# A change to a kernel

A Trainium2 kernel in Tile. Each change is traced through the code before it is run; then its result is given, and at the end why.

## The inputs

From the reference program:

~~~python
D_MODEL = 1024
BATCH = 1
SEQ = 1024
DEPTH = 1
HEAD_DIM = 64
N_Q_HEADS = 8
N_KV_HEADS = 2
WINDOW = 128
ATT_BLOCK = 128
N_BUCKETS = 32
MAX_DISTANCE = 128
REC_HEADS = 4
REC_KEY_DIM = 128
REC_VAL_DIM = 128
REC_CHUNK = 64
D_FF = 2816
PLE_DIM = 256
EPS = 1e-6
ATT_Q_W = N_Q_HEADS * HEAD_DIM
ATT_KV_W = N_KV_HEADS * HEAD_DIM
REC_K_W = REC_HEADS * REC_KEY_DIM
REC_V_W = REC_HEADS * REC_VAL_DIM
IN_W = ATT_Q_W + 2 * ATT_KV_W + 2 * REC_K_W + 2 * REC_V_W + 2 * D_MODEL
kernel_name = "hybrid_swa_hgrn2_macaron_block"
_drawn_inputs = setup_inputs
def setup_inputs(seed: int = 0) -> dict:
    key = jax.random.key(seed)
    ks = jax.random.split(key, 24)
    f32 = jnp.float32
    def nrm(k, shape, scale):
        return jax.random.normal(k, shape, f32) * scale
    def gain(k, shape):
        return 1.0 + 0.05 * jax.random.normal(k, shape, f32)
    return {
        "x": nrm(ks[0], (BATCH, SEQ, D_MODEL), 1.0),
        "p": nrm(ks[1], (DEPTH, BATCH, SEQ, PLE_DIM), 1.0),
        "rel_bias": nrm(ks[2], (N_BUCKETS, N_Q_HEADS), 0.5),
        "lb_param": nrm(ks[3], (DEPTH + 1, REC_K_W), 1.0),
        "norm_ffn1": gain(ks[4], (DEPTH, D_MODEL)),
        "w_ffn1_in": nrm(ks[5], (DEPTH, D_MODEL, 2 * D_FF), D_MODEL ** -0.5),
        "w_ffn1_out": nrm(ks[6], (DEPTH, D_FF, D_MODEL), D_FF ** -0.5),
        "norm_mix": gain(ks[7], (DEPTH, D_MODEL)),
        "w_in": nrm(ks[8], (DEPTH, D_MODEL, IN_W), D_MODEL ** -0.5),
        "attn_sinks": nrm(ks[9], (DEPTH, N_Q_HEADS), 1.0),
        "rec_norm": gain(ks[10], (DEPTH, REC_VAL_DIM)),
        "w_att_proj": nrm(ks[11], (DEPTH, ATT_Q_W, D_MODEL), ATT_Q_W ** -0.5),
        "w_rec_proj": nrm(ks[12], (DEPTH, REC_V_W, D_MODEL), REC_V_W ** -0.5),
        "w_out": nrm(ks[13], (DEPTH, D_MODEL, D_MODEL), D_MODEL ** -0.5),
        "norm_ffn2": gain(ks[14], (DEPTH, D_MODEL)),
        "w_ffn2_in": nrm(ks[15], (DEPTH, D_MODEL, 2 * D_FF), D_MODEL ** -0.5),
        "w_ffn2_out": nrm(ks[16], (DEPTH, D_FF, D_MODEL), D_FF ** -0.5),
        "norm_ple": gain(ks[17], (DEPTH, D_MODEL)),
        "w_ple_gate": nrm(ks[18], (DEPTH, D_MODEL, D_MODEL), D_MODEL ** -0.5),
        "w_ple_proj": nrm(ks[19], (DEPTH, PLE_DIM, D_MODEL), PLE_DIM ** -0.5),
        "norm_final": gain(ks[20], (D_MODEL,)),
    }
def setup_inputs(seed=0):
    import zlib
    import numpy as np
    out = dict(_drawn_inputs(seed))
    spreads = {}
    factors = {'norm_ffn1': 2.678,
     'attn_sinks': 8.0,
     'rec_norm': 3.9,
     'norm_ffn2': 3.284,
     'norm_ple': 54.312,
     'rel_bias': 3.733}
    for name, (base, spread) in spreads.items():
        noise = np.random.default_rng([zlib.crc32(name.encode()), seed]).standard_normal(out[name].shape)
        drawn = base * np.exp(spread * noise) if base else spread * noise
        out[name] = __import__('jax').numpy.asarray(drawn.astype(out[name].dtype))
    for name, factor in factors.items():
        out[name] = (out[name] * factor).astype(out[name].dtype)
    return out
~~~

## The kernel

This version passes the check below.

~~~python
from contextlib import ExitStack
import concourse.bass as bass
import concourse.tile as tile
from concourse import bass_utils, mybir
from concourse._compat import with_exitstack
F32 = mybir.dt.float32
F32R = mybir.dt.float32r
I32 = mybir.dt.int32
AF = mybir.ActivationFunctionType
ALU = mybir.AluOpType
AX = mybir.AxisListType
P = 128
T = 1024
HB = 512
D = 1024
DC = D // P
DFF = 2816
FC = DFF // P
PLE = 256
EPS = 1e-6
NEG = -1e30
ATT_SCALE = 64 ** -0.5
C_AQ, C_AK, C_AV, C_RQ, C_RF, C_RI, C_RG, C_GA, C_GB = 0, 512, 640, 768, 1280, 1792, 2304, 2816, 3840
NB = T // P
HALVES = (slice(0, HB), slice(HB, T))
R_FFN1, R_MIX, R_FFN2, R_PLE, R_FINAL, R_LB0, R_LB1, R_REC = 0, 8, 16, 24, 32, 40, 44, 48
N_ROWS = 49
@with_exitstack
def kernel_body(ctx: ExitStack, tc: tile.TileContext, x, p, rel_bias, lb_param, norm_ffn1, w_ffn1_in,
                      w_ffn1_out, norm_mix, w_in, attn_sinks, rec_norm, w_att_proj, w_rec_proj, w_out,
                      norm_ffn2, w_ffn2_in, w_ffn2_out, norm_ple, w_ple_gate, w_ple_proj, norm_final,
                      c_ident, c_onehot, c_negrow, c_levels, out):
    nc = tc.nc
    const = ctx.enter_context(tc.tile_pool(name="const", bufs=1))
    blk_pool = ctx.enter_context(tc.tile_pool(name="blk", bufs=38))
    stage = ctx.enter_context(tc.tile_pool(name="stage", bufs=3))
    scr_pool = ctx.enter_context(tc.tile_pool(name="scr", bufs=5))
    small = ctx.enter_context(tc.tile_pool(name="small", bufs=3))
    psum = ctx.enter_context(tc.tile_pool(name="psum", bufs=8, space=bass.MemoryType.PSUM))
    dram = ctx.enter_context(tc.tile_pool(name="dram", bufs=1, space=bass.MemoryType.DRAM))
    def blk(dt=F32, name="blk"):
        return blk_pool.tile([P, T], dt, name=name, tag="blk")
    def scr(name="scr"):
        return scr_pool.tile([P, HB], F32, name=name, tag="scr")
    def bank():
        return psum.tile([P, HB], F32, name="ps", tag="ps")
    def f32(t):
        return t.bitcast(F32)
    ident = const.tile([P, P], F32, name="ident")
    nc.sync.dma_start(ident, c_ident)
    levels = const.tile([P, 7 * 64], I32, name="levels")
    ones = const.tile([P, 1], F32, name="ones")
    nc.vector.memset(ones, 1.0)
    def split(src, dt_hi, dt_lo, hi_eng=None, lo_eng=None):
        (hi_eng or nc.scalar.copy)(dt_hi, src)
        (lo_eng or nc.vector).tensor_sub(dt_lo, src, f32(dt_hi))
    def load_w(src, kc):
        raw = stage.tile([P, kc * P], F32, name="wraw", tag="wraw")
        if callable(src):
            src(raw)
        else:
            nc.sync.dma_start(raw.rearrange("p (k c) -> p k c", c=P), src)
        hi = stage.tile([P, kc * P], F32R, name="whi", tag="whi")
        lo = stage.tile([P, kc * P], F32R, name="wlo", tag="wlo")
        split(raw, hi, lo)
        return hi, lo
    def passes(w, k, xhi, xlo):
        wh = w[0][:, k * P:(k + 1) * P]
        wl = w[1][:, k * P:(k + 1) * P]
        return (wh, xhi[k]), (wh, xlo[k]), (wl, xhi[k])
    def gemm_steps(w, kc, xhi, xlo, ps):
        for k in range(kc):
            for n, (wk, xk) in enumerate(passes(w, k, xhi, xlo)):
                for b in range(2):
                    nc.tensor.matmul(ps[b], wk, xk[:, HALVES[b]], start=(k == 0 and n == 0),
                                     stop=(k == kc - 1 and n == 2))
            yield
    def gemm(src, kc, xhi, xlo):
        w = load_w(src, kc)
        ps = [bank(), bank()]
        for _ in gemm_steps(w, kc, xhi, xlo, ps):
            pass
        return ps
    def cols(w, c, n=P, k0=0, kc=DC):
        return w[k0 * P:(k0 + kc) * P, c:c + n].rearrange("(k p) c -> p k c", p=P)
    def stats(acc, n_feat, name):
        ps = bank()
        for t in range(NB):
            nc.tensor.matmul(ps[:, t:t + 1], acc[:, t * P:(t + 1) * P], ones, start=True, stop=True)
        v = small.tile([P, NB], F32, name="st_v", tag="st_v")
        nc.vector.tensor_scalar(v, ps[:, 0:NB], 1.0 / n_feat, EPS, ALU.mult, ALU.add)
        s = small.tile([P, NB], F32, name="st_s", tag="st_s")
        nc.scalar.activation(s, v, AF.Sqrt)
        r = small.tile([P, NB], F32, name="st_r", tag="st_r")
        nc.vector.reciprocal(r, s)
        for _ in range(2):
            r2 = small.tile([P, NB], F32, name="st_r2", tag="st_r2")
            nc.vector.tensor_mul(r2, r, r)
            nc.vector.tensor_mul(r2, r2, v)
            nc.vector.tensor_scalar(r2, r2, -0.5, 1.5, ALU.mult, ALU.add)
            rn = small.tile([P, NB], F32, name="st_r", tag="st_r")
            nc.vector.tensor_mul(rn, r, r2)
            r = rn
        return r
    def bcast(r, name):
        rb = blk(name=name)
        for b in range(2):
            ps = bank()
            for t in range(4):
                nc.tensor.transpose(ps[:, t * P:(t + 1) * P], r[:, 4 * b + t:4 * b + t + 1].to_broadcast([P, P]),
                                    ident)
            nc.scalar.copy(rb[:, HALVES[b]], ps)
        return rb
    def add_square(acc, h, c):
        if c == 0:
            nc.scalar.activation(acc, h, AF.Square)
        else:
            for sl in HALVES:
                sq = scr("sq")
                nc.scalar.activation(sq, h[:, sl], AF.Square)
                nc.gpsimd.tensor_add(acc[:, sl], acc[:, sl], sq)
    def prep(h, gcol, name):
        hi = blk(F32R, name + "h")
        lo = blk(F32R, name + "l")
        for sl in HALVES:
            nc.scalar.activation(hi[:, sl], h[:, sl], AF.Copy, scale=gcol)
            nc.vector.scalar_tensor_tensor(lo[:, sl], h[:, sl], gcol, f32(hi)[:, sl], ALU.mult, ALU.subtract)
        return hi, lo
    xcol = []
    for c in range(DC):
        r = blk(name="xcol")
        nc.sync.dma_start(r.rearrange("p (t q) -> p t q", q=P),
                          x[0, :, c * P:(c + 1) * P].rearrange("(t p) q -> p t q", p=P))
        xcol.append(r)
    rows = const.tile([64, P], F32, name="rows")
    for r0, src in ((R_FFN1, norm_ffn1), (R_MIX, norm_mix), (R_FFN2, norm_ffn2), (R_PLE, norm_ple)):
        nc.scalar.dma_start(rows[r0:r0 + DC, :], src.rearrange("o (c q) -> (o c) q", q=P))
    nc.scalar.dma_start(rows[R_FINAL:R_FINAL + DC, :], norm_final.rearrange("(c q) -> c q", q=P))
    nc.scalar.dma_start(rows[R_LB0:R_LB0 + 8, :], lb_param.rearrange("l (c q) -> (l c) q", q=P))
    nc.scalar.dma_start(rows[R_REC:R_REC + 1, :], rec_norm)
    nc.scalar.dma_start(levels, c_levels)
    rel_t = const.tile([32, 8], F32, name="rel_t")
    nc.scalar.dma_start(rel_t, rel_bias)
    onehot = blk(name="onehot")
    nc.scalar.dma_start(onehot[0:32, 0:384], c_onehot)
    nc.scalar.dma_start(onehot[0:8, 384:768], c_negrow)
    sinks = const.tile([P, 8], F32, name="sinks")
    nc.scalar.dma_start(sinks, attn_sinks.to_broadcast([P, 8]))
    ps = bank()
    nc.tensor.transpose(ps[:, 0:N_ROWS], rows[0:N_ROWS, :], ident[0:N_ROWS, 0:N_ROWS])
    pcol = const.tile([P, N_ROWS], F32, name="pcol")
    nc.vector.tensor_copy(pcol, ps[:, 0:N_ROWS])
    def gain(r, c):
        return pcol[:, r + c:r + c + 1]
    hT = []
    acc = blk(name="acc")
    xg = []
    for c in range(DC):
        h = blk(name="hT")
        for b in range(2):
            ps = bank()
            for t in range(4):
                nc.tensor.transpose(ps[:, t * P:(t + 1) * P], xcol[c][:, (4 * b + t) * P:(4 * b + t + 1) * P], ident)
            (nc.vector.tensor_copy if b else nc.scalar.copy)(h[:, HALVES[b]], ps)
        hT.append(h)
        xg.append(prep(h, gain(R_FFN1, c), "xg"))
    for c in range(DC):
        add_square(acc, hT[c], c)
    rstd = bcast(stats(acc, D, "f1"), "rstd")
    ps = bank()
    nc.tensor.matmul(ps[0:8, 0:384], rel_t, onehot[0:32, 0:384], start=True, stop=True)
    relrow = small.tile([8, 384], F32, name="relrow", bufs=1)
    nc.vector.tensor_add(relrow, ps[0:8, 0:384], onehot[0:8, 384:768])
    reld = dram.tile([8, P * 384], F32, name="reld")
    nc.scalar.dma_start(reld.rearrange("h (r k) -> h r k", k=384),
                        relrow.rearrange("h (o k) -> h o k", o=1).to_broadcast([8, P, 384]))
    lbm = small.tile([P, 4], F32, name="lbm", bufs=1)
    nc.vector.tensor_max(lbm, pcol[:, R_LB0:R_LB0 + 4], pcol[:, R_LB1:R_LB1 + 4])
    lbe = small.tile([P, 2, 4], F32, name="lbe", bufs=1)
    for j, r in enumerate((R_LB0, R_LB1)):
        nc.vector.tensor_sub(lbe[:, j, :], pcol[:, r:r + 4], lbm)
    nc.scalar.activation(lbe, lbe, AF.Exp)
    lbs = small.tile([P, 4], F32, name="lbs", bufs=1)
    nc.vector.tensor_add(lbs, lbe[:, 0, :], lbe[:, 1, :])
    nc.vector.reciprocal(lbs, lbs)
    lb = const.tile([P, 4], F32, name="lb")
    nc.vector.tensor_mul(lb, lbe[:, 0, :], lbs)
    lb1 = const.tile([P, 4], F32, name="lb1")
    nc.vector.tensor_scalar(lb1, lb, -1.0, 1.0, ALU.mult, ALU.add)
    GROUPS = (6, 6, 5, 5)
    def swiglu(hT, xg, rstd, w_up, w_down, next_row, after):
        xhi = [a for a, _ in xg]
        xlo = [a for _, a in xg]
        f0 = 0
        nxt = []
        acc = None
        for gi, gn in enumerate(GROUPS):
            ghi, glo = [], []
            for f in range(f0, f0 + gn):
                pg = gemm(cols(w_up, f * P), DC, xhi, xlo)
                pu = gemm(cols(w_up, DFF + f * P), DC, xhi, xlo)
                gh, gl = blk(F32R, "gh"), blk(F32R, "gl")
                for b, sl in enumerate(HALVES):
                    a = scr("a")
                    nc.vector.tensor_mul(a, pg[b], rstd[:, sl])
                    nc.scalar.activation(a, a, AF.Silu)
                    u = scr("u")
                    nc.vector.tensor_mul(u, pu[b], rstd[:, sl])
                    nc.gpsimd.tensor_mul(a, a, u)
                    nc.scalar.copy(gh[:, sl], a)
                    nc.vector.tensor_sub(gl[:, sl], a, f32(gh)[:, sl])
                ghi.append(gh)
                glo.append(gl)
            last = gi == len(GROUPS) - 1
            for c in range(DC):
                ps = gemm(cols(w_down, c * P, P, f0, gn), gn, ghi, glo)
                for b, sl in enumerate(HALVES):
                    nc.vector.scalar_tensor_tensor(hT[c][:, sl], ps[b], 0.5, hT[c][:, sl], ALU.mult, ALU.add)
                if last:
                    if acc is None:
                        acc = blk(name="acc")
                    nxt.append(prep(hT[c], gain(next_row, c), "xg"))
                    add_square(acc, hT[c], c)
                    after(c)
            f0 += gn
        return nxt, acc
    hspill = dram.tile([DC, P, T], F32, name="hspill")
    def spill(c):
        nc.sync.dma_start(hspill[c], hT[c])
    xg, acc = swiglu(hT, xg, rstd, w_ffn1_in[0], w_ffn1_out[0], R_MIX, spill)
    rstd = bcast(stats(acc, D, "mix"), "rstd")
    W = w_in[0]
    xhi = [a for a, _ in xg]
    xlo = [a for _, a in xg]
    tasks = {}
    queue = []
    def proj_task(src, name):
        w = load_w(src, DC)
        ps = [bank(), bank()]
        yield from gemm_steps(w, DC, xhi, xlo, ps)
        o = blk(name=name)
        for b, sl in enumerate(HALVES):
            nc.vector.tensor_mul(o[:, sl], ps[b], rstd[:, sl])
        tasks[name] = o
    def gate_task(j, c):
        w = load_w(cols(W, (C_GA, C_GB)[j] + c * P), DC)
        ps = [bank(), bank()]
        yield from gemm_steps(w, DC, xhi, xlo, ps)
        for b, sl in enumerate(HALVES):
            o = scr("gl")
            nc.vector.tensor_mul(o, ps[b], rstd[:, sl])
            nc.sync.dma_start(gspill[j, c, :, sl], o)
    def pump(n):
        while n and queue:
            try:
                next(queue[0])
                n -= 1
            except StopIteration:
                queue.pop(0)
    def need(name):
        while name not in tasks:
            pump(1)
        return tasks.pop(name)
    def to_tok(src, name):
        o = blk(name=name)
        for b in range(2):
            ps = bank()
            for t in range(4):
                c = 4 * b + t
                nc.tensor.transpose(ps[:, t * P:(t + 1) * P], src[:, c * P:(c + 1) * P], ident)
            nc.scalar.copy(o[:, HALVES[b]], ps)
        return o
    def load_aq(i):
        def load(raw):
            rv = raw.rearrange("p (k j c) -> p k j c", j=2, c=64)
            for j in range(2):
                nc.sync.dma_start(rv[:, :, j, :], cols(W, C_AQ + (4 * j + i) * 64, 64))
        return load
    gspill = dram.tile([2, DC, P, T], F32, name="gspill")
    gates = [gate_task(j, c) for c in range(DC) for j in range(2)]
    def head_tasks(hh):
        return [proj_task(cols(W, c0 + hh * P), f"{n}{hh}")
                for n, c0 in (("ri", C_RI), ("rf", C_RF), ("rq", C_RQ), ("rg", C_RG))]
    queue += [proj_task(cols(W, C_AV), "av"), proj_task(load_aq(0), "aq0"), proj_task(cols(W, C_AK), "ak")]
    queue += [proj_task(load_aq(i), f"aq{i}") for i in range(1, 4)]
    queue += head_tasks(0) + gates[:6]
    for hh in range(1, 4):
        queue += head_tasks(hh)
    queue += gates[6:]
    bias = [blk(name="bias") for _ in range(2)]
    for j in range(2):
        src = bass.AP(reld.tensor, reld.offset + j * 4 * P * 384 + 127, [[383, P], [P * 384, 4], [1, 256]])
        nc.scalar.dma_start(bias[j].rearrange("p (h k) -> p h k", k=256), src)
    avT = need("av")
    aq = {0: need("aq0")}
    av = to_tok(avT, "av")
    ak = need("ak")
    def attention(i, u, q, dst):
        n0 = 2 * u
        s = blk(name="s")
        sv = s.rearrange("p (j n k) -> p j n k", j=2, n=2)
        for j in range(2):
            ps = bank()
            rows_ = slice(64 * j, 64 * j + 64)
            for m in range(2):
                n = n0 + m
                k0 = max(n - 1, 0) * P
                k1 = (n + 1) * P
                off = m * 256 + 256 - (k1 - k0)
                nc.tensor.matmul(ps[:, off:(m + 1) * 256], q[rows_, n * P:(n + 1) * P], ak[rows_, k0:k1],
                                 start=True, stop=True)
            bj = bias[j][:, i * 256:(i + 1) * 256]
            pv = ps.rearrange("p (n k) -> p n k", n=2)
            if n0 == 0:
                nc.vector.memset(sv[:, j, 0, 0:P], NEG)
                nc.vector.scalar_tensor_tensor(sv[:, j, 0, P:], pv[:, 0, P:], ATT_SCALE, bj[:, P:],
                                               ALU.mult, ALU.add)
                nc.vector.scalar_tensor_tensor(sv[:, j, 1, :], pv[:, 1, :], ATT_SCALE, bj, ALU.mult, ALU.add)
            else:
                nc.vector.scalar_tensor_tensor(
                    sv[:, j], pv, ATT_SCALE, bj.rearrange("p (o k) -> p o k", o=1).to_broadcast([P, 2, 256]),
                    ALU.mult, ALU.add)
        sink = sinks[:, i:i + 5:4].rearrange("p (j o) -> p j o", o=1).to_broadcast([P, 2, 2])
        m4 = small.tile([P, 2, 2], F32, name="m4", tag="m4")
        nc.vector.tensor_reduce(m4, sv, AX.X, ALU.max)
        nc.vector.tensor_max(m4, m4, sink)
        d4 = small.tile([P, 2, 2], F32, name="d4", tag="d4")
        nc.vector.tensor_sub(d4, sink, m4)
        nm4 = small.tile([P, 2, 2], F32, name="nm4", tag="nm4")
        nc.vector.tensor_scalar_mul(nm4, m4, -1.0)
        den = small.tile([P, 2, 2], F32, name="den", tag="den")
        for j in range(2):
            for m in range(2):
                nc.scalar.activation(sv[:, j, m, :], sv[:, j, m, :], AF.Exp, bias=nm4[:, j, m:m + 1],
                                     accum_out=den[:, j, m:m + 1])
        nc.scalar.activation(d4, d4, AF.Exp)
        nc.vector.tensor_add(den, den, d4)
        nc.vector.reciprocal(den, den)
        nc.vector.tensor_tensor(
            out=s.rearrange("p (a k) -> p a k", k=256), in0=s.rearrange("p (a k) -> p a k", k=256),
            in1=den.rearrange("p j (n o) -> p (j n) o", o=1).to_broadcast([P, 4, 256]), op=ALU.mult)
        yield
        sts = []
        for j in range(2):
            pt = bank()
            for a in range(4):
                if n0 == 0 and a == 0:
                    continue
                nc.tensor.transpose(pt[:, a * P:(a + 1) * P], s[:, (4 * j + a) * P:(4 * j + a + 1) * P], ident)
            a0 = P if n0 == 0 else 0
            st = scr("pT")
            nc.scalar.copy(st[:, a0:], pt[:, a0:])
            sts.append(st)
        yield
        po = bank()
        for j in range(2):
            st = sts[j]
            for m in range(2):
                n = n0 + m
                ks = [kb for kb in range(2) if n - 1 + kb >= 0]
                for kb in ks:
                    nc.tensor.matmul(po[64 * j:64 * j + 64, m * P:(m + 1) * P],
                                     av[:, (n - 1 + kb) * P + 64 * j:(n - 1 + kb) * P + 64 * j + 64],
                                     st[:, (2 * m + kb) * P:(2 * m + kb + 1) * P],
                                     start=(kb == ks[0]), stop=(kb == 1))
        nc.scalar.copy(dst[:, n0 * P:(n0 + 2) * P], po[:, 0:2 * P])
    def split_blk(src, name):
        hi, lo = blk(F32R, name + "h"), blk(F32R, name + "l")
        for sl in HALVES:
            split(src[:, sl], hi[:, sl], lo[:, sl])
        return hi, lo
    atts = []
    units = []
    outs = []
    for step in range(16 + 2):
        if step < 16:
            i, u = divmod(step, 4)
            if u == 0:
                q = aq.pop(0) if i == 0 else need(f"aq{i}")
                o = blk(name="att")
                outs.append(o)
            units.append(attention(i, u, q, o))
            next(units[step])
            pump(2)
        if 1 <= step <= 16:
            next(units[step - 1])
            pump(2)
        if step >= 2:
            next(units[step - 2], None)
            pump(2)
            if step % 4 == 1:
                atts.append(split_blk(outs[(step - 2) // 4], "as"))
    def pairs(ap, b):
        v = ap.rearrange("p (n x b) -> p n x b", x=2, b=b)
        return v[:, :, 0, :], v[:, :, 1, :]
    def hgrn(hh):
        vT = need(f"ri{hh}")
        f = need(f"rf{hh}")
        q = need(f"rq{hh}")
        rg = need(f"rg{hh}")
        k = blk(name="rk")
        for sl in HALVES:
            nc.scalar.activation(f[:, sl], f[:, sl], AF.Sigmoid)
            nc.vector.tensor_scalar(f[:, sl], f[:, sl], lb1[:, hh:hh + 1], lb[:, hh:hh + 1], ALU.mult, ALU.add)
            nc.vector.tensor_scalar(k[:, sl], f[:, sl], -1.0, 1.0, ALU.mult, ALU.add)
        nc.scalar.activation(rg, rg, AF.Sigmoid)
        yield
        vtok = to_tok(vT, "ri")
        yield
        at = blk(name="at")
        for b in range(2):
            ps = bank()
            for t in range(4):
                cs = slice((4 * b + t) * P, (4 * b + t + 1) * P)
                nc.tensor.matmul(ps[:, t * P:(t + 1) * P], k[:, cs], q[:, cs], start=True, stop=True)
            nc.vector.tensor_tensor(
                out=at[:, HALVES[b]].rearrange("p (c t) -> p c t", t=P), in0=ps.rearrange("p (c t) -> p c t", t=P),
                in1=ident.rearrange("p (o t) -> p o t", o=1).to_broadcast([P, 4, P]), op=ALU.mult)
        yield
        nc.gpsimd.tensor_mul(q, q, f)
        yield
        qs, ks, fl = q, k, f
        for lv in range(7):
            b = 1 << lv
            nb = 64 // b
            ps = bank()
            qu = qs.rearrange("p (c n x b) -> p c n x b", c=NB, x=2, b=b)[:, :, :, 1, :]
            for c in range(NB):
                nc.tensor.matmul(ps[:, c * 64:(c + 1) * 64], ks[:, c * P:(c + 1) * P], qu[:, c],
                                 start=True, stop=True)
            nc.vector.copy_predicated(
                at.rearrange("p (c n x b) -> p c n x b", c=NB, x=2, b=b)[:, :, :, 1, :],
                levels[:, lv * 64:(lv + 1) * 64].rearrange("p (o n b) -> p o n b", o=1, b=b)
                .to_broadcast([P, NB, nb, b]),
                ps.rearrange("p (c n b) -> p c n b", c=NB, b=b))
            n = T // b // 2
            fv = fl[:, 0:2 * n].rearrange("p (n x) -> p n x", x=2)
            fL, fU = fv[:, :, 0:1], fv[:, :, 1:2]
            kl, _ = pairs(ks, b)
            _, qu2 = pairs(qs, b)
            nc.gpsimd.tensor_tensor(out=qu2, in0=qu2, in1=fL.to_broadcast([P, n, b]), op=ALU.mult)
            nc.vector.tensor_tensor(out=kl, in0=kl, in1=fU.to_broadcast([P, n, b]), op=ALU.mult)
            fn = scr("F")
            nc.vector.tensor_tensor(out=fn[:, 0:n].rearrange("p (n x) -> p n x", x=1), in0=fL, in1=fU, op=ALU.mult)
            fl = fn
            yield
        kt = to_tok(ks, "kst")
        yield
        S = blk(name="S")
        dps = [bank(), bank()]
        for c in range(NB - 1):
            cs = slice(c * P, (c + 1) * P)
            d = dps[c // 4][:, (c % 4) * P:(c % 4 + 1) * P]
            nc.tensor.matmul(d, kt[:, cs], vtok[:, cs], start=True, stop=True)
            nx = S[:, (c + 1) * P:(c + 2) * P]
            if c == 0:
                nc.vector.tensor_copy(nx, d)
            else:
                nc.vector.scalar_tensor_tensor(nx, S[:, cs], fl[:, c:c + 1], d, ALU.mult, ALU.add)
        yield
        yield
        o = blk(name="rec")
        for b in range(2):
            ps = bank()
            for t in range(4):
                c = 4 * b + t
                cs = slice(c * P, (c + 1) * P)
                nc.tensor.matmul(ps[:, t * P:(t + 1) * P], vtok[:, cs], at[:, cs], start=True, stop=(c == 0))
                if c:
                    nc.tensor.matmul(ps[:, t * P:(t + 1) * P], S[:, cs], qs[:, cs], start=False, stop=True)
            nc.scalar.copy(o[:, HALVES[b]], ps)
        sq = blk(name="rsq")
        nc.scalar.activation(sq, o, AF.Square)
        yield
        r = stats(sq, P, "rec")
        yield
        rr = bcast(r, "rrstd")
        nc.gpsimd.tensor_mul(rg, rg, rr)
        nc.vector.scalar_tensor_tensor(o, o, gain(R_REC, 0), rg, ALU.mult, ALU.mult)
        recs.append(o)
    recs = []
    for hh in range(4):
        for _ in hgrn(hh):
            pump(2)
    recs = [split_blk(a, "rs") for a in recs]
    while queue:
        pump(1)
    def load_att_proj(c):
        def load(raw):
            for j in range(2):
                nc.sync.dma_start(
                    raw[64 * j:64 * j + 64, :].rearrange("p (k c) -> p k c", c=P),
                    w_att_proj[0, 256 * j:256 * j + 256, c * P:(c + 1) * P].rearrange("(k p) c -> p k c", p=64))
        return load
    def load_gates(c):
        g = []
        for j in range(2):
            t = blk(name="gate")
            nc.sync.dma_start(t, gspill[j, c])
            nc.scalar.activation(t, t, AF.Sigmoid)
            g.append(t)
        return g
    ms = []
    gts = {0: load_gates(0)}
    for c in range(DC):
        if c + 1 < DC:
            gts[c + 1] = load_gates(c + 1)
        ga, gb = gts.pop(c)
        pa = gemm(load_att_proj(c), 4, [a for a, _ in atts], [a for _, a in atts])
        pb = gemm(cols(w_rec_proj[0], c * P, P, 0, 4), 4, [a for a, _ in recs], [a for _, a in recs])
        mh, ml = blk(F32R, "mh"), blk(F32R, "ml")
        for b, sl in enumerate(HALVES):
            nc.vector.tensor_mul(ga[:, sl], pa[b], ga[:, sl])
            nc.vector.tensor_mul(gb[:, sl], pb[b], gb[:, sl])
            nc.gpsimd.tensor_add(ga[:, sl], ga[:, sl], gb[:, sl])
            split(ga[:, sl], mh[:, sl], ml[:, sl])
        ms.append((mh, ml))
    acc = blk(name="acc")
    xg = []
    for c in range(DC):
        h = blk(name="hT")
        nc.sync.dma_start(h, hspill[c])
        ps = gemm(cols(w_out[0], c * P), DC, [a for a, _ in ms], [a for _, a in ms])
        for b, sl in enumerate(HALVES):
            nc.vector.tensor_add(h[:, sl], ps[b], h[:, sl])
        xg.append(prep(h, gain(R_FFN2, c), "xg"))
        add_square(acc, h, c)
        nc.sync.dma_start(hspill[c], h)
    rstd = bcast(stats(acc, D, "f2"), "rstd")
    hT = []
    for c in range(DC):
        h = blk(name="hT")
        nc.sync.dma_start(h, hspill[c])
        hT.append(h)
    xg, acc = swiglu(hT, xg, rstd, w_ffn2_in[0], w_ffn2_out[0], R_PLE, lambda c: None)
    rstd = bcast(stats(acc, D, "ple"), "rstd")
    prow = [blk(name="prow") for _ in range(2)]
    for c in range(2):
        nc.sync.dma_start(prow[c].rearrange("p (t q) -> p t q", q=P),
                          p[0, 0, :, c * P:(c + 1) * P].rearrange("(t p) q -> p t q", p=P))
    xhi = [a for a, _ in xg]
    xlo = [a for _, a in xg]
    pt = []
    orow = []
    acc = blk(name="acc")
    def finish(c, hgs):
        for b in range(2):
            ps = bank()
            for t in range(4):
                nc.tensor.transpose(ps[:, t * P:(t + 1) * P], hgs[b][:, t * P:(t + 1) * P], ident)
                tt = 4 * b + t
                (nc.scalar.copy if t % 2 else nc.vector.tensor_copy)(
                    orow[tt][:, c * P:(c + 1) * P], ps[:, t * P:(t + 1) * P])
    pending = None
    for c in range(DC):
        pg = gemm(cols(w_ple_gate[0], c * P), DC, xhi, xlo)
        if c == 0:
            for j in range(2):
                ph, pl = blk(F32R, "ph"), blk(F32R, "pl")
                for b, sl in enumerate(HALVES):
                    ps = bank()
                    for t in range(4):
                        nc.tensor.transpose(ps[:, t * P:(t + 1) * P],
                                            prow[j][:, (4 * b + t) * P:(4 * b + t + 1) * P], ident)
                    split(ps, ph[:, sl], pl[:, sl])
                pt.append((ph, pl))
            orow = [blk(name="orow") for _ in range(NB)]
        if pending:
            finish(*pending)
        pp = gemm(cols(w_ple_proj[0], c * P, P, 0, 2), 2, [a for a, _ in pt], [a for _, a in pt])
        h = hT[c]
        hgs = []
        for b, sl in enumerate(HALVES):
            g = scr("g")
            nc.vector.tensor_mul(g, pg[b], rstd[:, sl])
            nc.scalar.activation(g, g, AF.Sigmoid)
            nc.vector.tensor_mul(g, pp[b], g)
            nc.gpsimd.tensor_add(h[:, sl], h[:, sl], g)
            if c == 0:
                nc.scalar.activation(acc[:, sl], h[:, sl], AF.Square)
            else:
                sq = scr("sq")
                nc.scalar.activation(sq, h[:, sl], AF.Square)
                nc.gpsimd.tensor_add(acc[:, sl], acc[:, sl], sq)
            hg = scr("hg")
            nc.vector.tensor_scalar_mul(hg, h[:, sl], gain(R_FINAL, c))
            hgs.append(hg)
        pending = (c, hgs)
    finish(*pending)
    r = stats(acc, D, "fin")
    for t in range(NB):
        if t % 2:
            nc.scalar.activation(orow[t], orow[t], AF.Copy, scale=r[:, t:t + 1])
        else:
            nc.vector.tensor_scalar_mul(orow[t], orow[t], r[:, t:t + 1])
        nc.sync.dma_start(out[0, t * P:(t + 1) * P, :], orow[t])
_INS = ['x', 'p', 'rel_bias', 'lb_param', 'norm_ffn1', 'w_ffn1_in', 'w_ffn1_out', 'norm_mix', 'w_in',
        'attn_sinks', 'rec_norm', 'w_att_proj', 'w_rec_proj', 'w_out', 'norm_ffn2', 'w_ffn2_in', 'w_ffn2_out',
        'norm_ple', 'w_ple_gate', 'w_ple_proj', 'norm_final']
def _constants():
    import numpy as np
    ident = np.eye(P, dtype=np.float32)
    dist = 255 - np.arange(384)
    n = np.maximum(dist, 0)
    large = 16 + (np.log(np.maximum(n, 1) / 16) / np.log(128 / 16) * 16).astype(np.int32)
    bucket = np.where(n < 16, n, np.minimum(large, 31))
    valid = (dist >= 0) & (dist < 128)
    onehot = ((np.arange(32)[:, None] == bucket[None, :]) & valid[None, :]).astype(np.float32)
    negrow = np.broadcast_to(np.where(valid, 0.0, NEG).astype(np.float32), (8, 384))
    lev = np.zeros((P, 7, 64), np.int32)
    s = np.arange(P)
    for lv in range(7):
        b = 1 << lv
        u = np.arange(P).reshape(-1, 2, b)[:, 1, :].reshape(-1)
        lev[:, lv, :] = ((s[:, None] // (2 * b)) == (u[None, :] // (2 * b))) & ((s[:, None] // b) % 2 == 0)
    return [("ident", ident), ("onehot", onehot), ("negrow", negrow), ("levels", lev.reshape(P, 7 * 64))]
def kernel(**inputs):
    import numpy as _np
    import concourse.bacc as _bacc
    import concourse.tile as _tile
    from concourse import mybir as _mybir
    from concourse.bass_utils import run_bass_kernel_spmd as _run
    nc = _bacc.Bacc("TRN2", target_bir_lowering=False, num_devices=1)
    arrays, args = {}, []
    for name, a in [(n, inputs[n]) for n in _INS] + _constants():
        a = _np.ascontiguousarray(a)
        arrays[f"in_{name}_dram"] = a
        args.append(nc.dram_tensor(f"in_{name}_dram", a.shape, _mybir.dt.from_np(a.dtype),
                                   kind="ExternalInput").ap())
    args.append(nc.dram_tensor("out_0_dram", (1, T, D), F32, kind="ExternalOutput").ap())
    with _tile.TileContext(nc) as tc:
        kernel_body(tc, *args)
    r = _run(nc, [arrays], core_ids=[0])
    return r.results[0]["out_0_dram"]
~~~

## The check

Each version is built for the chip and then run in the instruction-level simulator with its race detector on. The run must end, and the outputs must be finite and agree with the reference within bounds. A version can fail by a data race, a semaphore race, a deadlock, NaN or inf, wrong values, a read of memory that it has not written, or a refusal by the build. The simulator fills memory that was never written with NaN and refuses most reads of bytes that still belong to an earlier tile. Tile gives a tile its slot at its first write; tiles of one tag take their slots in the order in which the code first writes them, while other ready work may be reordered; a deadlock over slots is found when the kernel is built.

## Change 1, to the kernel above

~~~diff
--- before.py
+++ after.py
@@ -68,12 +68,19 @@
         wh = w[0][:, k * P:(k + 1) * P]
         wl = w[1][:, k * P:(k + 1) * P]
         return (wh, xhi[k]), (wh, xlo[k]), (wl, xhi[k])
+    side = []
+    def side_step():
+        if side:
+            side[0][0] -= 1
+            if side[0][0] == 0:
+                side.pop(0)[1]()
     def gemm_steps(w, kc, xhi, xlo, ps):
         for k in range(kc):
             for n, (wk, xk) in enumerate(passes(w, k, xhi, xlo)):
                 for b in range(2):
                     nc.tensor.matmul(ps[b], wk, xk[:, HALVES[b]], start=(k == 0 and n == 0),
                                      stop=(k == kc - 1 and n == 2))
+            side_step()
             yield
     def gemm(src, kc, xhi, xlo):
         w = load_w(src, kc)
@@ -83,22 +90,22 @@
         return ps
     def cols(w, c, n=P, k0=0, kc=DC):
         return w[k0 * P:(k0 + kc) * P, c:c + n].rearrange("(k p) c -> p k c", p=P)
-    def stats(acc, n_feat, name):
+    def stats(acc, n_feat, nt=NB):
         ps = bank()
-        for t in range(NB):
+        for t in range(nt):
             nc.tensor.matmul(ps[:, t:t + 1], acc[:, t * P:(t + 1) * P], ones, start=True, stop=True)
-        v = small.tile([P, NB], F32, name="st_v", tag="st_v")
-        nc.vector.tensor_scalar(v, ps[:, 0:NB], 1.0 / n_feat, EPS, ALU.mult, ALU.add)
-        s = small.tile([P, NB], F32, name="st_s", tag="st_s")
+        v = small.tile([P, nt], F32, name="st_v", tag="st_v")
+        nc.vector.tensor_scalar(v, ps[:, 0:nt], 1.0 / n_feat, EPS, ALU.mult, ALU.add)
+        s = small.tile([P, nt], F32, name="st_s", tag="st_s")
         nc.scalar.activation(s, v, AF.Sqrt)
-        r = small.tile([P, NB], F32, name="st_r", tag="st_r")
+        r = small.tile([P, nt], F32, name="st_r", tag="st_r")
         nc.vector.reciprocal(r, s)
-        for _ in range(2):
-            r2 = small.tile([P, NB], F32, name="st_r2", tag="st_r2")
+        for _ in range(1):
+            r2 = small.tile([P, nt], F32, name="st_r2", tag="st_r2")
             nc.vector.tensor_mul(r2, r, r)
             nc.vector.tensor_mul(r2, r2, v)
             nc.vector.tensor_scalar(r2, r2, -0.5, 1.5, ALU.mult, ALU.add)
-            rn = small.tile([P, NB], F32, name="st_r", tag="st_r")
+            rn = small.tile([P, nt], F32, name="st_r", tag="st_r")
             nc.vector.tensor_mul(rn, r, r2)
             r = rn
         return r
@@ -111,6 +118,13 @@
                                     ident)
             nc.scalar.copy(rb[:, HALVES[b]], ps)
         return rb
+    R = {}
+    def stats_later(acc, name):
+        def first():
+            R["r"] = stats(acc, D)
+        def second():
+            R["rstd"] = bcast(R["r"], "rstd")
+        side.extend([[4, first], [3, second]])
     def add_square(acc, h, c):
         if c == 0:
             nc.scalar.activation(acc, h, AF.Square)
@@ -126,69 +140,87 @@
             nc.scalar.activation(hi[:, sl], h[:, sl], AF.Copy, scale=gcol)
             nc.vector.scalar_tensor_tensor(lo[:, sl], h[:, sl], gcol, f32(hi)[:, sl], ALU.mult, ALU.subtract)
         return hi, lo
+    rows = const.tile([64, P], F32, name="rows")
+    nc.sync.dma_start(rows[R_FFN1:R_FFN1 + DC, :], norm_ffn1.rearrange("o (c q) -> (o c) q", q=P))
     xcol = []
     for c in range(DC):
         r = blk(name="xcol")
-        nc.sync.dma_start(r.rearrange("p (t q) -> p t q", q=P),
-                          x[0, :, c * P:(c + 1) * P].rearrange("(t p) q -> p t q", p=P))
+        for b in range(2):
+            nc.sync.dma_start(r[:, HALVES[b]].rearrange("p (t q) -> p t q", q=P),
+                              x[0, HALVES[b], c * P:(c + 1) * P].rearrange("(t p) q -> p t q", p=P))
         xcol.append(r)
-    rows = const.tile([64, P], F32, name="rows")
-    for r0, src in ((R_FFN1, norm_ffn1), (R_MIX, norm_mix), (R_FFN2, norm_ffn2), (R_PLE, norm_ple)):
+    for r0, src in ((R_MIX, norm_mix), (R_FFN2, norm_ffn2), (R_PLE, norm_ple)):
         nc.scalar.dma_start(rows[r0:r0 + DC, :], src.rearrange("o (c q) -> (o c) q", q=P))
     nc.scalar.dma_start(rows[R_FINAL:R_FINAL + DC, :], norm_final.rearrange("(c q) -> c q", q=P))
     nc.scalar.dma_start(rows[R_LB0:R_LB0 + 8, :], lb_param.rearrange("l (c q) -> (l c) q", q=P))
     nc.scalar.dma_start(rows[R_REC:R_REC + 1, :], rec_norm)
-    nc.scalar.dma_start(levels, c_levels)
-    rel_t = const.tile([32, 8], F32, name="rel_t")
-    nc.scalar.dma_start(rel_t, rel_bias)
-    onehot = blk(name="onehot")
-    nc.scalar.dma_start(onehot[0:32, 0:384], c_onehot)
-    nc.scalar.dma_start(onehot[0:8, 384:768], c_negrow)
-    sinks = const.tile([P, 8], F32, name="sinks")
-    nc.scalar.dma_start(sinks, attn_sinks.to_broadcast([P, 8]))
-    ps = bank()
-    nc.tensor.transpose(ps[:, 0:N_ROWS], rows[0:N_ROWS, :], ident[0:N_ROWS, 0:N_ROWS])
     pcol = const.tile([P, N_ROWS], F32, name="pcol")
-    nc.vector.tensor_copy(pcol, ps[:, 0:N_ROWS])
     def gain(r, c):
         return pcol[:, r + c:r + c + 1]
+    ps = bank()
+    nc.tensor.transpose(ps[:, 0:DC], rows[0:DC, :], ident[0:DC, 0:DC])
+    nc.vector.tensor_copy(pcol[:, 0:DC], ps[:, 0:DC])
     hT = []
     acc = blk(name="acc")
     xg = []
     for c in range(DC):
         h = blk(name="hT")
-        for b in range(2):
+        hi = blk(F32R, "xgh")
+        lo = blk(F32R, "xgl")
+        for b, sl in enumerate(HALVES):
             ps = bank()
             for t in range(4):
                 nc.tensor.transpose(ps[:, t * P:(t + 1) * P], xcol[c][:, (4 * b + t) * P:(4 * b + t + 1) * P], ident)
-            (nc.vector.tensor_copy if b else nc.scalar.copy)(h[:, HALVES[b]], ps)
+            nc.scalar.activation(hi[:, sl], ps, AF.Copy, scale=gain(R_FFN1, c))
+            nc.vector.scalar_tensor_tensor(lo[:, sl], ps, gain(R_FFN1, c), f32(hi)[:, sl], ALU.mult, ALU.subtract)
+            (nc.vector.tensor_copy if b else nc.scalar.copy)(h[:, sl], ps)
         hT.append(h)
-        xg.append(prep(h, gain(R_FFN1, c), "xg"))
-    for c in range(DC):
-        add_square(acc, hT[c], c)
-    rstd = bcast(stats(acc, D, "f1"), "rstd")
-    ps = bank()
-    nc.tensor.matmul(ps[0:8, 0:384], rel_t, onehot[0:32, 0:384], start=True, stop=True)
-    relrow = small.tile([8, 384], F32, name="relrow", bufs=1)
-    nc.vector.tensor_add(relrow, ps[0:8, 0:384], onehot[0:8, 384:768])
+        xg.append((hi, lo))
+    def first_stats():
+        for c in range(DC):
+            add_square(acc, hT[c], c)
+    def first_acc():
+        R["r"] = stats(acc, D)
+    def first_rstd():
+        R["rstd"] = bcast(R["r"], "rstd")
+    side.extend([[6, first_stats], [9, first_acc], [1, first_rstd]])
+    def small_params():
+        ps = bank()
+        nc.tensor.transpose(ps[:, 0:N_ROWS], rows[0:N_ROWS, :], ident[0:N_ROWS, 0:N_ROWS])
+        nc.vector.tensor_copy(pcol[:, DC:], ps[:, DC:N_ROWS])
+    sinks = const.tile([P, 8], F32, name="sinks")
+    lb = const.tile([P, 4], F32, name="lb")
+    lb1 = const.tile([P, 4], F32, name="lb1")
     reld = dram.tile([8, P * 384], F32, name="reld")
-    nc.scalar.dma_start(reld.rearrange("h (r k) -> h r k", k=384),
-                        relrow.rearrange("h (o k) -> h o k", o=1).to_broadcast([8, P, 384]))
-    lbm = small.tile([P, 4], F32, name="lbm", bufs=1)
-    nc.vector.tensor_max(lbm, pcol[:, R_LB0:R_LB0 + 4], pcol[:, R_LB1:R_LB1 + 4])
-    lbe = small.tile([P, 2, 4], F32, name="lbe", bufs=1)
-    for j, r in enumerate((R_LB0, R_LB1)):
-        nc.vector.tensor_sub(lbe[:, j, :], pcol[:, r:r + 4], lbm)
-    nc.scalar.activation(lbe, lbe, AF.Exp)
-    lbs = small.tile([P, 4], F32, name="lbs", bufs=1)
-    nc.vector.tensor_add(lbs, lbe[:, 0, :], lbe[:, 1, :])
-    nc.vector.reciprocal(lbs, lbs)
-    lb = const.tile([P, 4], F32, name="lb")
-    nc.vector.tensor_mul(lb, lbe[:, 0, :], lbs)
-    lb1 = const.tile([P, 4], F32, name="lb1")
-    nc.vector.tensor_scalar(lb1, lb, -1.0, 1.0, ALU.mult, ALU.add)
+    def parameters():
+        small_params()
+        nc.scalar.dma_start(levels, c_levels)
+        rel_t = const.tile([32, 8], F32, name="rel_t")
+        nc.scalar.dma_start(rel_t, rel_bias)
+        onehot = blk(name="onehot")
+        nc.scalar.dma_start(onehot[0:32, 0:384], c_onehot)
+        nc.scalar.dma_start(onehot[0:8, 384:768], c_negrow)
+        nc.scalar.dma_start(sinks, attn_sinks.to_broadcast([P, 8]))
+        ps = bank()
+        nc.tensor.matmul(ps[0:8, 0:384], rel_t, onehot[0:32, 0:384], start=True, stop=True)
+        relrow = small.tile([8, 384], F32, name="relrow", bufs=1)
+        nc.vector.tensor_add(relrow, ps[0:8, 0:384], onehot[0:8, 384:768])
+        nc.scalar.dma_start(reld.rearrange("h (r k) -> h r k", k=384),
+                            relrow.rearrange("h (o k) -> h o k", o=1).to_broadcast([8, P, 384]))
+        lbm = small.tile([P, 4], F32, name="lbm", bufs=1)
+        nc.vector.tensor_max(lbm, pcol[:, R_LB0:R_LB0 + 4], pcol[:, R_LB1:R_LB1 + 4])
+        lbe = small.tile([P, 2, 4], F32, name="lbe", bufs=1)
+        for j, r in enumerate((R_LB0, R_LB1)):
+            nc.vector.tensor_sub(lbe[:, j, :], pcol[:, r:r + 4], lbm)
+        nc.scalar.activation(lbe, lbe, AF.Exp)
+        lbs = small.tile([P, 4], F32, name="lbs", bufs=1)
+        nc.vector.tensor_add(lbs, lbe[:, 0, :], lbe[:, 1, :])
+        nc.vector.reciprocal(lbs, lbs)
+        nc.vector.tensor_mul(lb, lbe[:, 0, :], lbs)
+        nc.vector.tensor_scalar(lb1, lb, -1.0, 1.0, ALU.mult, ALU.add)
+    side.append([20, parameters])
     GROUPS = (6, 6, 5, 5)
-    def swiglu(hT, xg, rstd, w_up, w_down, next_row, after):
+    def swiglu(hT, xg, w_up, w_down, next_row, after):
         xhi = [a for a, _ in xg]
         xlo = [a for _, a in xg]
         f0 = 0
@@ -197,15 +229,25 @@
         for gi, gn in enumerate(GROUPS):
             ghi, glo = [], []
             for f in range(f0, f0 + gn):
-                pg = gemm(cols(w_up, f * P), DC, xhi, xlo)
-                pu = gemm(cols(w_up, DFF + f * P), DC, xhi, xlo)
+                wg = load_w(cols(w_up, f * P), DC)
+                wu = load_w(cols(w_up, DFF + f * P), DC)
+                pg, pu = [bank(), bank()], [bank(), bank()]
+                sg = gemm_steps(wg, DC, xhi, xlo, pg)
+                su = gemm_steps(wu, DC, xhi, xlo, pu)
+                if f == 0:
+                    for _ in zip(sg, su):
+                        pass
+                for _ in sg:
+                    pass
+                for _ in su:
+                    pass
                 gh, gl = blk(F32R, "gh"), blk(F32R, "gl")
                 for b, sl in enumerate(HALVES):
                     a = scr("a")
-                    nc.vector.tensor_mul(a, pg[b], rstd[:, sl])
+                    nc.vector.tensor_mul(a, pg[b], R["rstd"][:, sl])
                     nc.scalar.activation(a, a, AF.Silu)
                     u = scr("u")
-                    nc.vector.tensor_mul(u, pu[b], rstd[:, sl])
+                    nc.vector.tensor_mul(u, pu[b], R["rstd"][:, sl])
                     nc.gpsimd.tensor_mul(a, a, u)
                     nc.scalar.copy(gh[:, sl], a)
                     nc.vector.tensor_sub(gl[:, sl], a, f32(gh)[:, sl])
@@ -227,8 +269,8 @@
     hspill = dram.tile([DC, P, T], F32, name="hspill")
     def spill(c):
         nc.sync.dma_start(hspill[c], hT[c])
-    xg, acc = swiglu(hT, xg, rstd, w_ffn1_in[0], w_ffn1_out[0], R_MIX, spill)
-    rstd = bcast(stats(acc, D, "mix"), "rstd")
+    xg, acc = swiglu(hT, xg, w_ffn1_in[0], w_ffn1_out[0], R_MIX, spill)
+    stats_later(acc, "mix")
     W = w_in[0]
     xhi = [a for a, _ in xg]
     xlo = [a for _, a in xg]
@@ -240,7 +282,7 @@
         yield from gemm_steps(w, DC, xhi, xlo, ps)
         o = blk(name=name)
         for b, sl in enumerate(HALVES):
-            nc.vector.tensor_mul(o[:, sl], ps[b], rstd[:, sl])
+            nc.vector.tensor_mul(o[:, sl], ps[b], R["rstd"][:, sl])
         tasks[name] = o
     def gate_task(j, c):
         w = load_w(cols(W, (C_GA, C_GB)[j] + c * P), DC)
@@ -248,7 +290,7 @@
         yield from gemm_steps(w, DC, xhi, xlo, ps)
         for b, sl in enumerate(HALVES):
             o = scr("gl")
-            nc.vector.tensor_mul(o, ps[b], rstd[:, sl])
+            nc.vector.tensor_mul(o, ps[b], R["rstd"][:, sl])
             nc.sync.dma_start(gspill[j, c, :, sl], o)
     def pump(n):
         while n and queue:
@@ -472,7 +514,7 @@
         sq = blk(name="rsq")
         nc.scalar.activation(sq, o, AF.Square)
         yield
-        r = stats(sq, P, "rec")
+        r = stats(sq, P)
         yield
         rr = bcast(r, "rrstd")
         nc.gpsimd.tensor_mul(rg, rg, rr)
@@ -526,74 +568,88 @@
         xg.append(prep(h, gain(R_FFN2, c), "xg"))
         add_square(acc, h, c)
         nc.sync.dma_start(hspill[c], h)
-    rstd = bcast(stats(acc, D, "f2"), "rstd")
+    stats_later(acc, "f2")
     hT = []
     for c in range(DC):
         h = blk(name="hT")
         nc.sync.dma_start(h, hspill[c])
         hT.append(h)
-    xg, acc = swiglu(hT, xg, rstd, w_ffn2_in[0], w_ffn2_out[0], R_PLE, lambda c: None)
-    rstd = bcast(stats(acc, D, "ple"), "rstd")
+    xg, acc = swiglu(hT, xg, w_ffn2_in[0], w_ffn2_out[0], R_PLE, lambda c: None)
+    stats_later(acc, "ple")
     prow = [blk(name="prow") for _ in range(2)]
     for c in range(2):
         nc.sync.dma_start(prow[c].rearrange("p (t q) -> p t q", q=P),
                           p[0, 0, :, c * P:(c + 1) * P].rearrange("(t p) q -> p t q", p=P))
-    xhi = [a for a, _ in xg]
-    xlo = [a for _, a in xg]
     pt = []
-    orow = []
-    acc = blk(name="acc")
-    def finish(c, hgs):
-        for b in range(2):
-            ps = bank()
-            for t in range(4):
-                nc.tensor.transpose(ps[:, t * P:(t + 1) * P], hgs[b][:, t * P:(t + 1) * P], ident)
-                tt = 4 * b + t
-                (nc.scalar.copy if t % 2 else nc.vector.tensor_copy)(
-                    orow[tt][:, c * P:(c + 1) * P], ps[:, t * P:(t + 1) * P])
-    pending = None
-    for c in range(DC):
-        pg = gemm(cols(w_ple_gate[0], c * P), DC, xhi, xlo)
-        if c == 0:
-            for j in range(2):
-                ph, pl = blk(F32R, "ph"), blk(F32R, "pl")
-                for b, sl in enumerate(HALVES):
-                    ps = bank()
-                    for t in range(4):
-                        nc.tensor.transpose(ps[:, t * P:(t + 1) * P],
-                                            prow[j][:, (4 * b + t) * P:(4 * b + t + 1) * P], ident)
-                    split(ps, ph[:, sl], pl[:, sl])
-                pt.append((ph, pl))
-            orow = [blk(name="orow") for _ in range(NB)]
-        if pending:
-            finish(*pending)
-        pp = gemm(cols(w_ple_proj[0], c * P, P, 0, 2), 2, [a for a, _ in pt], [a for _, a in pt])
-        h = hT[c]
-        hgs = []
-        for b, sl in enumerate(HALVES):
-            g = scr("g")
-            nc.vector.tensor_mul(g, pg[b], rstd[:, sl])
+    orow = {}
+    def embed():
+        for j in range(2):
+            ph, pl = blk(F32R, "ph"), blk(F32R, "pl")
+            for b, sl in enumerate(HALVES):
+                ps = bank()
+                for t in range(4):
+                    nc.tensor.transpose(ps[:, t * P:(t + 1) * P],
+                                        prow[j][:, (4 * b + t) * P:(4 * b + t + 1) * P], ident)
+                split(ps, ph[:, sl], pl[:, sl])
+            pt.append((ph, pl))
+    def product(src, kc, xs, sl):
+        w = load_w(src, kc)
+        ps = bank()[:, 0:sl.stop - sl.start]
+        for k in range(kc):
+            for n, (wk, xk) in enumerate(passes(w, k, [a for a, _ in xs], [a for _, a in xs])):
+                nc.tensor.matmul(ps, wk, xk[:, sl], start=(k == 0 and n == 0), stop=(k == kc - 1 and n == 2))
+            side_step()
+        return ps
+    def turn(c, t0, n, hg):
+        ps = bank()
+        for t in range(n):
+            nc.tensor.transpose(ps[:, t * P:(t + 1) * P], hg[:, t * P:(t + 1) * P], ident)
+            (nc.scalar.copy if t % 2 else nc.vector.tensor_copy)(
+                orow[t0 + t][:, c * P:(c + 1) * P], ps[:, t * P:(t + 1) * P])
+    def final(t0, n, acc):
+        r = stats(acc, D, n)
+        for t in range(n):
+            o = orow.pop(t0 + t)
+            if t % 2:
+                nc.scalar.activation(o, o, AF.Copy, scale=r[:, t:t + 1])
+            else:
+                nc.vector.tensor_scalar_mul(o, o, r[:, t:t + 1])
+            nc.sync.dma_start(out[0, (t0 + t) * P:(t0 + t + 1) * P, :], o)
+    turns, finals = [], []
+    for g0, gn in ((0, 4), (4, 2), (6, 2)):
+        sl = slice(g0 * P, (g0 + gn) * P)
+        width = gn * P
+        acc = scr_pool.tile([P, HB], F32, name="facc", tag="facc", bufs=2)[:, 0:width]
+        for c in range(DC):
+            pg = product(cols(w_ple_gate[0], c * P), DC, xg, sl)
+            if not pt:
+                embed()
+            if turns:
+                turn(*turns.pop(0))
+            elif finals:
+                final(*finals.pop(0))
+            if c == 0:
+                for t in range(gn):
+                    orow[g0 + t] = blk(name="orow")
+            pp = product(cols(w_ple_proj[0], c * P, P, 0, 2), 2, pt, sl)
+            h = hT[c][:, sl]
+            g = scr("g")[:, 0:width]
+            nc.vector.tensor_mul(g, pg, R["rstd"][:, sl])
             nc.scalar.activation(g, g, AF.Sigmoid)
-            nc.vector.tensor_mul(g, pp[b], g)
-            nc.gpsimd.tensor_add(h[:, sl], h[:, sl], g)
+            nc.vector.tensor_mul(g, pp, g)
+            nc.vector.tensor_add(h, h, g)
+            hg = scr("hg")[:, 0:width]
+            nc.gpsimd.tensor_scalar_mul(hg, h, gain(R_FINAL, c))
             if c == 0:
-                nc.scalar.activation(acc[:, sl], h[:, sl], AF.Square)
+                nc.scalar.activation(acc, h, AF.Square)
             else:
-                sq = scr("sq")
-                nc.scalar.activation(sq, h[:, sl], AF.Square)
-                nc.gpsimd.tensor_add(acc[:, sl], acc[:, sl], sq)
-            hg = scr("hg")
-            nc.vector.tensor_scalar_mul(hg, h[:, sl], gain(R_FINAL, c))
-            hgs.append(hg)
-        pending = (c, hgs)
-    finish(*pending)
-    r = stats(acc, D, "fin")
-    for t in range(NB):
-        if t % 2:
-            nc.scalar.activation(orow[t], orow[t], AF.Copy, scale=r[:, t:t + 1])
-        else:
-            nc.vector.tensor_scalar_mul(orow[t], orow[t], r[:, t:t + 1])
-        nc.sync.dma_start(out[0, t * P:(t + 1) * P, :], orow[t])
+                sq = scr("sq")[:, 0:width]
+                nc.scalar.activation(sq, h, AF.Square)
+                nc.vector.tensor_add(acc, acc, sq)
+            turns.append((c, g0, gn, hg))
+        finals.append((g0, gn, acc))
+    turn(*turns.pop(0))
+    final(*finals.pop(0))
 _INS = ['x', 'p', 'rel_bias', 'lb_param', 'norm_ffn1', 'w_ffn1_in', 'w_ffn1_out', 'norm_mix', 'w_in',
         'attn_sinks', 'rec_norm', 'w_att_proj', 'w_rec_proj', 'w_out', 'norm_ffn2', 'w_ffn2_in', 'w_ffn2_out',
         'norm_ple', 'w_ple_gate', 'w_ple_proj', 'norm_final']
~~~

### Trace

1. The hunks, in order.
- `side` and `side_step()`: a list of countdown callbacks, run once per k inside `gemm_steps`.
- `stats(acc, n_feat, nt=NB)`: variable width, one Newton round instead of two.
- `stats_later`: queues `stats` and `bcast` as callbacks at counts 4 and 3, with results in `R`.
- Head: `rows` is loaded in two parts, x in halves, `pcol` in two column ranges; hi/lo are made straight from PSUM.
- Parameters become a callback: `onehot` (tag blk), `relrow`, `reld`, `lb`, `sinks`, `levels`.
- `swiglu`: two weight loads and four banks per f, interleaved by `zip` at f == 0, with `R["rstd"]` read.
- Projection and gate tasks read `R["rstd"]`; the recurrent `stats` call loses its name.
- Tail: three token groups (0,4), (4,2), (6,2); new tag `facc` with bufs=2, new lists `turns` and `finals`, and the output DMA moved into `final`.

2. Is `R["rstd"]` set before its first read? The counts at the head are 6, 9, 1, 20. At f = 0, `zip(sg, su)` makes 8 + 8 = 16 side steps, each taken before its `yield`. `first_stats` runs at step 6, `first_acc` at 15, `first_rstd` at 16, on the last k of `su`. The ninth `next(sg)` ends the zip, and the following `for _ in su` finishes `su`. The reads `nc.vector.tensor_mul(a, pg[b], R["rstd"][:, sl])` come after that, so the tile exists under that name.

3. When does `parameters` run? At step 36: f = 1 takes steps 17 to 32, so it falls at k = 3 of `sg` for f = 2. Readers of `pcol[:, DC:]` begin with `gain(R_MIX, c)` in the last group. `sinks`, `lb` and `levels` are read in attention and recurrence, and `reld` by the bias DMA, all later. Before that only `pcol[:, 0:8]` is read, and it is written by `nc.vector.tensor_copy(pcol[:, 0:DC], ps[:, 0:DC])` from rows 0 to 7, loaded by the first sync DMA.

4. Could banks run out at these points? Four are open for pg and pu; `stats` takes one and `bcast` two, making seven of eight. `parameters` takes two in turn. Each side bank is evacuated by an instruction that needs nothing from the open products. No cycle forms.

5. Do the blk slots suffice? At f = 0 the peak is hT 8, xg 16, acc 1, rstd 1, plus xcol 8 if still held: 34 of 38. At f = 2 it is 24 + rstd + four gh/gl + `onehot` = 30. A full group of 6 gives 24 + 1 + 12 = 37, and `onehot` is last read in its own callback. The last group holds 10 gh/gl and a new acc, with the old xg freed after the last up product.

6. Do the later `stats_later` calls land in time? "mix": the first `proj_task` makes 8 steps, with stats at 4 and bcast at 7; its `tensor_mul` follows the eighth. "f2": both fall inside f = 0 of the second swiglu. "ple": both fall in the first 8-step `product`, and `R["rstd"]` is read after pp. The closure keeps its own `acc` as an argument, so the tail's rebinding of `acc` does not disturb it.

7. Are the new operands legal? `nc.gpsimd.tensor_scalar_mul(hg, h, gain(R_FINAL, c))` is SBUF to SBUF with a [P, 1] scalar; the skill's PSUM page bars GpSimd only from PSUM. `lo` is computed with one PSUM tensor input, `ps`, the other being SBUF, which keeps that page's limit of one PSUM tensor input. One Newton round after Sqrt and reciprocal still squares a small error; no fault follows from it.

8. Tail, first trips. Group (0,4), c = 0: `turns` and `finals` are empty, so neither branch runs; `orow[0..3]` are made; at the end `turns.append((0, 0, 4, hg))`. At c = 1: `if turns:` is true, `turn(*turns.pop(0))` empties the list, and the trip ends by appending (1, 0, 4, hg). At c = 7 one entry is left, and then `finals.append((0, 4, acc))`.

9. Middle trip: group (4,2), c = 0. `turns` holds (7, 0, 4, hg), so the `turn` branch runs. `elif finals:` is not reached. The trip appends (0, 4, 2, hg). At c = 1 does the list stand empty, so that `final` can run? No: it holds the entry of c = 0. Every trip pops one and appends one, so `turns` has length 1 at every test after the very first. The branch `final(*finals.pop(0))` inside the loop is never taken.

10. Last trip: after group (6,2), c = 7, `turns` holds one entry and `finals` holds three: (0,4), (4,2), (6,2). After the loop stand exactly `turn(*turns.pop(0))` and `final(*finals.pop(0))`. That single `final` is (0, 4, acc): t = 0..3, writing `out[0, 0:512, :]`. The only other place that writes `out` was removed by the diff. Rows 512 to 1023 of `out` receive no DMA at all.

11. Does `facc` with bufs=2 stop the build before that? Three tiles share the tag. The first is held until `final(0, 4, acc)` after the loop, because its `stats` reads it there. The second has no reader beyond its own adds, since its `final` is never called, so it is released after c = 7 of group (4,2). The third first writes at c = 0 of group (6,2). Slots come from a free pool, and the second's slot is free by then, so the write proceeds. Under strict rotation it would wait on the first tile. Then scr would fill with `sq` tiles waiting for their adds, the turn of c = 6 would lack its `hg`, and the bank of the later `stats` would queue behind that turn's bank. That would be a deadlock, but it needs rotation, not a free pool.

12. Other tail spaces. blk: xg 16, hT 8, rstd 1, pt 4, orow at most 8, makes 37 once acc and prow are released; `orow` tiles of groups two and three are released after their last turn, with no reader to wait for. scr: g, hg, sq and the previous hg make four of five.

13. What the check sees. Half of the output is never written on any schedule. Unwritten memory is filled with NaN in the simulator, so rows 512 to 1023 come back as NaN; no instruction reads those bytes, so no read is refused. The forecast is a build and run that end, with non-finite outputs. Second in rank is a slot deadlock on `facc`, if slots are handed out by rotation; finite wrong values would need the output buffer to start as zeros. The change reads as a real optimization whose drain of `finals` is incomplete, not as a probe.

Verdict before the run: it produces NaN or inf (chance of passing: 3 in 100).

### Result

The version produced NaN or inf.

~~~text
output 0 (1, 1024, 1024): relative error nan (under 2e-2 is asked for); farthest at (0, 512, 0): nan for 0.6668275594711304; 524288 of 1048576 elements are not finite
~~~

## Trying a fix

Steps 9 and 10 found this: 524288 non-finite elements are 512 tokens by 1024 features, and index (0, 512, 0) is the first of rows 512 to 1023. A repair must run a group's `final` directly after its last `turn`, so `elif finals:` is the line to mend.

~~~diff
--- before.py
+++ after.py
@@ -627,5 +627,5 @@
             if turns:
                 turn(*turns.pop(0))
-            elif finals:
+            if finals:
                 final(*finals.pop(0))
             if c == 0:
~~~

At c = 0 of groups two and three the last `turn` of the previous group runs, then its `final`; the third is drained after the loop. All eight row blocks are written, and each `facc` tile has its last reader before the third is first written. `stats` needs one bank beside pg and the turn's bank, and blk stays at 37. The remaining risk is a finite error in rows 0 to 511 that the NaN hid. Chance of passing: 93 in 100.

The patched version passed the check.

The run confirms the cure on the check's inputs, not on a chip. The patch undoes nothing else of the change. Draining all of `finals` only after the loop would need a third `facc` slot of 2 KiB per partition. By a count of the pools less than 1 KiB is left of the about 208 KiB that the Trainium skill's page on SBUF gives as usable, so another tag would have to give up a slot first (not run).

"Must run … directly" is too strong: after the last turn is enough, if early enough to free a `facc` slot for the third. "Each `facc` tile has its last reader before the third is first written" holds only for the first two.

## Why change 1 failed

Each entry appended to a deferred queue has to be drained. The rule comes from the code: `final` holds the only DMA to `out`. The kernel before the change wrote `out` in a plain loop over all `NB` blocks, with no queue.

The NaN is the simulator's fill; a chip would return whatever its buffer held in those rows, so half the output would be wrong there too (not run).

The trace in hindsight. Steps 8 to 10 decided it, and step 13 drew the NaN from them. Step 3 has two harmless slips: `parameters` itself reads `pcol[:, 40:48]` for `lbm` and `lbe`, right after `small_params` writes it and well before `gain(R_MIX, c)`; and the first sync DMA is the one of `ident`, with that of rows 0 to 7 after it.

Step 11's doubt about `facc` stayed conditional on how slots are handed out. The result shows that the build and run ended, so no slot deadlock occurred with the first tile held to the end. The patched version still has `bufs=2`, but it runs `final(0, 4, acc)` in the second group, before the third `facc` tile is first written. Step 7's single Newton round is in the patched version too, which met the check.

To carry over. When work that the result needs moves into a deferred queue drained inside a loop, count pushes and pops over every trip, and check that an `elif` drain is reachable when the branch before it is refilled each trip.
